# A change to a kernel

A Trainium2 kernel in raw Bass. Each change is traced through the code before it is run; then its result is given, and at the end why.

## The inputs

From the reference program:

~~~python
D_MODEL = 2048
BATCH = 1
SEQ = 256
DEPTH = 1
PLE_DIM = 256
EPS = 1e-6
GM_CHUNK = 128
GM_GROUP_DIM = 128
GM_GROUPS = D_MODEL // 256
GM_WIDTH = GM_GROUPS * GM_GROUP_DIM
DN_HEAD_DIM = 128
DN_HEADS = D_MODEL // DN_HEAD_DIM
DN_WIDTH = DN_HEADS * DN_HEAD_DIM
DN_CONV = 4
DN_CHUNK = 64
D_FF = ((-(-(8 * D_MODEL) // 3) + 255) // 256) * 256
IN_SIZES = (2 * GM_WIDTH, 3 * DN_WIDTH, DN_WIDTH, DN_HEADS, DN_HEADS, 2 * D_MODEL)
IN_WIDTH = sum(IN_SIZES)
IN_SPLIT_POINTS = tuple(int(c) for c in np.cumsum(IN_SIZES)[:-1])
kernel_name = "hybrid_gmlp_gated_deltanet_block"
~~~

The reference program's inputs, by name, type and shape:

~~~text
x: float32 [1, 256, 2048]
p: float32 [1, 1, 256, 256]
norm_mix: float32 [1, 2048]
w_in: float32 [1, 2048, 14368]
gm_v_norm: float32 [1, 1024]
gm_w_s: float32 [1, 8, 128, 128]
gm_b_s: float32 [1, 8, 128]
dn_conv_w: float32 [1, 4, 6144]
dn_a_log: float32 [1, 16]
dn_dt_bias: float32 [1, 16]
dn_out_norm: float32 [1, 128]
w_branch_a: float32 [1, 1024, 2048]
w_branch_b: float32 [1, 2048, 2048]
w_out: float32 [1, 2048, 2048]
norm_ffn: float32 [1, 2048]
w_gate_up: float32 [1, 2048, 11264]
w_down: float32 [1, 5632, 2048]
ple_norm: float32 [1, 2048]
w_ple_gate: float32 [1, 2048, 2048]
w_ple_proj: float32 [1, 256, 2048]
norm_final: float32 [2048]
~~~

## The kernel

This version passes the check below. Parts that the changes do not touch are left out, as marked.

~~~python
import numpy as np
import concourse.bass as bass
from concourse import mybir
F32 = mybir.dt.float32
F32R = mybir.dt.float32r
ACT = mybir.ActivationFunctionType
ALU = mybir.AluOpType
ds = bass.ds
P = 128
SEQ = 256
D = 2048
TILES = SEQ // P
KD = D // P
HEADS = 16
GROUP = 4
NGROUPS = HEADS // GROUP
GM = 1024
GMT = GM // P
FF = 5632
KF = FF // P
PLE = 256
COLS = 256
WIDE = 512
HALF_K = 4
WIDE_K = 2
RING = 4
# ... lines 27 to 29 left out
HID = D // P // HALF_K
HGM = GM // P // HALF_K
HFF = KF // HALF_K
HWIDE = D // P // WIDE_K
GH = 8 * HID
NB = D // COLS
FB = FF // COLS
BLK_U, BLK_V, BLK_Q, BLK_K, BLK_DV, BLK_Z, BLK_GA, BLK_GB = 0, 2, 4, 8, 12, 16, 20, 24
# ... lines 38 to 44 stand in the diff
_h, _u = 0, [0, 0]
for _name, _n, _per, _uses in PLAN:
    H0[_name], PER[_name], U0[_name] = _h, _per, (tuple(_u), _uses)
    _h += _n * _per
# ... lines 49 to 55 stand in the diff
    return H0[phase] + PER[phase] * i + n
def use_of(phase, i, buf, n):
    base, per = U0[phase]
    return base[buf] + per[buf] * i + n
def build(nc, win, wba, wa, wb, wo, wgu, wd, wpg, wpp, xT_d, pT_d, cols_d, hv_d, gmw_d, gmb_d, fin_d, out_d):
# ... lines 61 to 70 left out
    def sem(name):
        return nc.alloc_semaphore(name)
# ... lines 73 to 75 left out
    xT = at("xT", [P, KD, SEQ], F32)
    ax = at("ax", [P, KD, 2, SEQ], F32R)
# ... lines 78 to 80 left out
    def shared(name, shape, dt, kib):
        return at(name, shape, dt, offset=region + int(kib * 1024))
# ... lines 83 to 100 left out
    vnew = shared("vnew", [P, 8, P], F32, 74)
    p32 = shared("p32", [P, 8, 32], F32, 78)
# ... lines 103 to 109 stand in the diff
    gmb = shared("gmb", [P, GMT, P], F32, 36)
    ytmp = shared("ytmp", [P, GMT, SEQ], F32, 16)
# ... lines 112 to 119 left out
    yahi, yalo = ya[:, :, 0], ya[:, :, 1]
# ... lines 121 to 137 left out
    rcol = at("rcol", [P, TILES], F32)
# ... lines 139 to 143 left out
    vsum = at("vsum", [P, 2, TILES], F32)
    vrms = at("vrms", [P, TILES], F32)
    sqsum = at("sqsum", [P, 2, SEQ], F32)
    t = [at(f"t{n}", [P, GROUP, SEQ], F32) for n in range(3)]
    praw = t[1][:, 0:PLE // P]
# ... lines 149 to 153 left out
    phi, plo = px[:, :, 0], px[:, :, 1]
    acc = [nc.alloc_psum_tensor(f"acc{n}", [P, 2, WIDE], F32) for n in range(2)]
# ... lines 156 to 159 left out
    accv = [a[:].rearrange("p m (q n) -> p m q n", q=2) for a in acc]
    spare = [x[:].rearrange("p m (q n) -> p m q n", q=2) for x in ps]
    psv = [heads(x, SEQ) for x in psf]
    psq = [heads(x, P) for x in psf]
# ... lines 164 to 171 stand in the diff
    x0_sq, x0_hi, x0_lo = sem("x0_sq"), sem("x0_hi"), sem("x0_lo")
    ba_out, rcol_out, rcol_done = sem("ba_out"), sem("rcol_out"), sem("rcol_done")
# ... lines 174 to 179 left out
    qk_len, qk_mean, k_inv, k_rooted, k_diag_done, k_rows_out = (sem("qk_len"), sem("qk_mean"), sem("k_inv"), sem("k_rooted"),
                                                                 sem("k_diag_done"), sem("k_rows_out"))
    k_normed, diff_done, decay_done, qdec_done = sem("k_normed"), sem("diff_done"), sem("decay_done"), sem("qdec_done")
    gram_m_out, gram_q_out, negm_done, qkT_done = sem("gram_m_out"), sem("gram_q_out"), sem("negm_done"), sem("qkT_done")
# ... lines 184 to 188 left out
    delta_out, delta_act, delta_dve = sem("delta_out"), sem("delta_act"), sem("delta_dve")
    o_len, o_mean, o_root, o_diag, o_rows, ps_free = (sem("o_len"), sem("o_mean"), sem("o_root"), sem("o_diag"), sem("o_rows"),
                                                      sem("ps_free"))
    o_gained, diagT_in, eye_made, diag_turned = sem("o_gained"), sem("diagT_in"), sem("eye_made"), sem("diag_turned")
    gm_masked, v_gelu, v_mean, v_root, v_normed = sem("gm_masked"), sem("v_gelu"), sem("v_mean"), sem("v_root"), sem("v_normed")
    u_scaled, u_gelu, sv_out, sv_biased, ya_dve, ya_hi, ya_lo = (sem("u_scaled"), sem("u_gelu"), sem("sv_out"), sem("sv_biased"),
                                                               sem("ya_dve"), sem("ya_hi"), sem("ya_lo"))
    z_scaled, z_silu, yb_hi, yb_lo = sem("z_scaled"), sem("z_silu"), sem("yb_hi"), sem("yb_lo")
    gate_scaled, gate_sig, mix_prod, mix_hi, mix_lo = sem("gate_scaled"), sem("gate_sig"), sem("mix_prod"), sem("mix_hi"), sem("mix_lo")
    res = [{k: sem(f"{k}{n}") for k in ("xh", "x", "sq", "gain", "added", "hi", "lo")} for n in range(2)]
    ff_scaled, ff_silu, ff_gate, ff_prod, ff_hi, ff_lo = (sem("ff_scaled"), sem("ff_silu"), sem("ff_gate"), sem("ff_prod"),
                                                        sem("ff_hi"), sem("ff_lo"))
    p_in, p_hi, p_lo, pw_done = sem("p_in"), sem("p_hi"), sem("p_lo"), sem("pw_done")
# ... lines 202 to 210 left out
    def load_half(sp, src, row, h, n):
        if not (isinstance(h, int) and h < RING):
            sp.wait_ge(lo_done, h - RING + 1)
        sp.dma_start(raw[:, n % RING], src[ds(row, P), :].rearrange("p (k n) -> p k n", k=HALF_K)).then_inc(raw_in[n % RING], 16)
    def split_hi(act, phase, i, n):
        h, s = half_of(phase, i, n + LEAD), (n + LEAD) % RING
        if isinstance(h, int) and h >= TOTAL:
            return
        act.wait_ge(raw_in[s], i * (16 * PER[phase] // RING) + 16 * (H0[phase] // RING + (n + LEAD) // RING + 1))
        if not (isinstance(h, int) and h < RING):
            act.wait_ge(half_used, h - RING + 1)
        nc.scalar.activation(whi[:, s], raw[:, s], ACT.Copy).then_inc(hi_done, 1)
    def split_lo(dve, phase, i, n):
        h, s = half_of(phase, i, n + LEAD), (n + LEAD) % RING
        if isinstance(h, int) and h >= TOTAL:
            return
        dve.wait_ge(hi_done, h + 1)
        nc.vector.tensor_tensor(wlo[:, s], raw[:, s], whi[:, s].bitcast(F32), ALU.subtract).then_inc(lo_done, 1)
    whi_w = whi[:].rearrange("p s (k a) n -> p s k (a n)", k=WIDE_K)
    wlo_w = wlo[:].rearrange("p s (k a) n -> p s k (a n)", k=WIDE_K)
    def times_high(o, s, kt, m, x, k, begin):
        nc.tensor.matmul(o, whi[:, s, kt, m * P:(m + 1) * P], x[:, k].rearrange("p q n -> p (q n)"), start=begin, stop=False,
                         skip_group_check=True)
    def times_low(o, s, kt, m, x, k, end):
        return nc.tensor.matmul(o[:, 0:SEQ], wlo[:, s, kt, m * P:(m + 1) * P], x[:, k, 0], start=False, stop=end,
                                skip_group_check=True)
# ... lines 237 to 252 stand in the diff
                for m in range(2):
                    times_high(acc[buf][:, m], s, kt, m, x, HALF_K * h + kt, first and kt == 0)
            pe.wait_ge(lo_done, half_of(phase, i, n) + 1)
            for kt in range(HALF_K):
                for m in range(2):
                    mm = times_low(acc[buf][:, m], s, kt, m, x, HALF_K * h + kt, last and kt == HALF_K - 1)
        mm.then_inc(half_used, 1)
    def acc_free(pe, phase, i, buf, n):
        u = use_of(phase, i, buf, n)
        if not (isinstance(u, int) and u == 0):
            pe.wait_ge(acc_read[buf], u)
    def acc_full(eng, phase, i, end):
        eng.wait_ge(half_used, half_of(phase, i, end))
# ... lines 266 to 273 left out
    def carry_wait(eng):
        eng.sem_inc(waits_carried, 1)
# ... lines 276 to 279 left out
    def piece(ap, j):
# ... lines 281 to 311 stand in the diff
                                               (wa, 0, HGM, 2 * HID), (wb, 0, HID, 2 * HID + HGM)):
                        for n in range(halves):
                            load_half(sp, w, (row + (2 * i + b) * halves + n) * P, half_of("mix", i, MIX * b + n0 + n), MIX * b + n0 + n)
            with sp.Fori(0, 2) as i:
# ... lines 316 to 339 left out
        def _(pool):
# ... lines 341 to 398 left out
            pool.wait_ge(vT_out, NGROUPS)
            pool.dma_start(gmw[:], gmw_d).then_inc(gm_in, 16)
            pool.wait_ge(k_rows_out, NGROUPS)
            pool.dma_start(praw, pT_d).then_inc(p_in, 16)
            pool.wait_ge(delta_out, 5 * NGROUPS - 1)
            pool.dma_start(gmb[:].rearrange("p g n -> p (g n)"), gmb_d.to_broadcast([P, GM])).then_inc(gm_bias_in, 16)
# ... lines 405 to 410 stand in the diff
                g.memset(sqsum[:], 0.0).then_inc(s["added"], 1)
                pool.wait_ge(s["added"], 1)
                with pool.Fori(0, 2) as i:
                    for q in range(4):
                        pool.wait_ge(s["sq"], 4 * i + q + 1)
                        g.tensor_tensor(sqsum[:], sqsum[:], piece(t[1], q % 2), ALU.add).then_inc(s["added"], 1)
                        pool.wait_ge(s["added"], 4 * i + q + 2)
            residual(0)
            with pool.Fori(0, FB // 2) as i:
                for j in range(2):
                    pool.wait_ge(ff_silu, 2 * i + j + 1)
                    g.tensor_tensor(piece(t[1], j), piece(t[0], j), over(R[:], 2), ALU.mult).then_inc(ff_gate, 1)
# ... lines 423 to 440 left out
        def _(pe):
            mm = nc.tensor.matmul
            def gemm(phase, i, n0, halves, buf, use, x, rows=False, after=None):
                acc_free(pe, phase, i, buf, use)
                for n in range(halves):
                    use_half(pe, phase, i, n0 + n, buf, n == 0, n == halves - 1, n, x, rows)
                    if after and n in after:
                        after[n]()
# ... lines 449 to 452 left out
            def beta_a():
                pe.wait_ge(wba_scaled, 1)
                for k in range(KD):
                    last = mm(psf[1][0:48, 0:SEQ], wba_sb[:, k], xT[:, k], start=(k == 0), stop=(k == KD - 1))
                last.then_inc(ba_out, 1)
                pe.wait_ge(r_done, 1)
                for m in range(TILES):
                    last = mm(psf[0][:, WIDE + m:WIDE + m + 1], R[0:1, m * P:(m + 1) * P], ones[0:1, 0:1], start=True, stop=True)
                last.then_inc(rcol_out, 1)
# ... lines 462 to 472 left out
            def x_part(c):
                return lambda: pe.wait_ge(x0_lo, c + 1)
# ... lines 475 to 580 left out
            def second_tile(d):
# ... lines 582 to 585 left out
                last.then_inc(delta_out, 1)
            def outputs(d):
                pe.wait_ge(delta_act, 3 * d + 2)
                pe.wait_ge(qdec_done, d + 1)
# ... lines 590 to 593 left out
                last.then_inc(delta_out, 1)
# ... lines 595 to 599 left out
            def o_row(d):
                pe.wait_ge(o_diag, d + 1)
# ... lines 602 to 608 stand in the diff
                def put(n, f, *a):
                    if n0 <= n < n0 + width:
                        steps.setdefault(n - n0, []).append(lambda: f(*a))
                if d is not None:
# ... lines 613 to 630 stand in the diff
                pe.wait_ge(v_normed, TILES)
                pe.wait_ge(gm_masked, 1)
                pe.wait_ge(ps_free, NGROUPS + 1)
                for x in range(GMT):
                    for m in range(TILES):
                        last = mm(psv[x // 4][:, x % 4, m * P:(m + 1) * P], vg[:, m, x * P:(x + 1) * P], gmw[:, x], start=True, stop=True)
# ... lines 637 to 655 stand in the diff
            for b in range(4):
                gemm("out", 0, b * HID, HID, b % 2, b // 2, mx, after={2: operand_ready(mix_lo, 8)} if b == 0 else None)
            with pe.Fori(1, 2) as i:
# ... lines 659 to 669 left out
            def turn_x(part):
                pe.wait_ge(res[1]["x"], 4 * part + 4)
# ... lines 672 to 729 left out
        def _(act):
            f = nc.scalar.activation
            def split(phase, i, a, b):
                for n in range(a, b):
                    split_hi(act, phase, i, n)
            def root(n):
                act.wait_ge(mean_inv, 2 * n + 2)
                f(R[:], Rt[:], ACT.Sqrt).then_inc(r_done, 1)
            def low_part(phase, i, end, buf, dst):
                acc_full(act, phase, i, end)
                f(dst, accv[buf][:, :, 1], ACT.Copy).then_inc(low_taken, 1)
# ... lines 741 to 745 left out
                low_part("qkvz", g, (7 + b) * HID, b, tiles(oT, 2 * g + b))
# ... lines 747 to 756 left out
            def silu_z0(g):
                silu_z(0, g)
            def silu_z1(g):
# ... lines 760 to 779 stand in the diff
                act.wait_ge(conv_silu, 2 * g + p + 1)
                f(t[c][:], conv[c][:], ACT.Square).then_inc(qk_sq, 1)
            def silu_k(g):
                silu_qk(1, 0, g)
            def silu_q(g):
                silu_qk(0, 1, g)
            def k_root(d):
                act.wait_ge(k_inv, d + 1)
                f(length[:, 1], length[:, 1], ACT.Sqrt).then_inc(k_rooted, 1)
            def g_exp(d):
                rows_in(act, d)
                f(vnew[:, 4:8], gb[:, :, P:SEQ], ACT.Exp).then_inc(exp_done, 1)
            def g_store(g):
                act.wait_ge(ba_dve, 7)
                carry_wait(act)
                act.dma_start(scratch_g, bg[32:48, :]).then_inc(g_stored, 16)
            def g_load(g):
                act.wait_ge(g_stored, 16)
                carry_wait(act)
                load_rows(act, 0, g_first_in)
            def decay_m(d):
                act.wait_ge(diff_done, 2 * d + 1)
                f(negm[:], negm[:], ACT.Exp, scale=-1.0).then_inc(decay_done, 1)
            def decay_q(d):
                act.wait_ge(diff_done, 2 * d + 2)
                f(qkT[:], qkT[:], ACT.Exp).then_inc(decay_done, 1)
            def silu_v(d):
# ... lines 807 to 831 left out
            def store_m(g):
# ... lines 833 to 837 left out
            def load_m(g):
# ... lines 839 to 849 left out
            def load_diag(d):
                act.wait_ge(x_stored, 64 * (d + 1))
                carry_wait(act)
# ... lines 853 to 860 stand in the diff
                act.wait_ge(ba_dve, 1)
                f(bg[0:16, :], g1[0:16, :], ACT.Sigmoid).then_inc(ba_act, 1)
                f(hv[32:48, 2:3], hv[32:48, 1:2], ACT.Exp).then_inc(ba_act, 1)
                act.wait_ge(ba_dve, 3)
                f(g2[32:48, :], g2[32:48, :], ACT.Exp, scale=-1.0).then_inc(ba_act, 1)
                act.wait_ge(ba_act, 3)
                f(g2[32:48, :], g2[32:48, :], ACT.Ln, bias=1.0).then_inc(ba_act, 1)
            def tails():
                act.wait_ge(ba_dve, 7)
                f(bg[64:80, 0:P], bg[32:48, 0:P], ACT.Exp, bias=bg[32:48, P - 1:P], scale=-1.0).then_inc(ba_act, 1)
# ... lines 871 to 893 stand in the diff
                        block_part((n // HID - 1) % 8, g if n else g - 1)
                    split_hi(act, "qkvz", g, n)
                    for stage in START.get(n, ()) if n < 5 else ():
                        stage(g)
                    for stage in FINISH.get(n, ()):
# ... lines 899 to 968 stand in the diff
                    for b in range(4):
                        split(phase, i, b * halves, (b + 1) * halves)
                        act.wait_ge(s["gain"], 4 * i + b + 1)
                        f(tiles(ahi, 4 * i + b), piece(t[0], b % 2), ACT.Copy).then_inc(s["hi"], 1)
                        act.wait_ge(s["added"], 1 + 4 * i + (0, 0, 1, 2)[b])
                        f(piece(t[1], b % 2), tiles(xT, 4 * i + b), ACT.Square).then_inc(s["sq"], 1)
            residual(0, "out", HID)
            def ffn(i, first=False):
                for b in range(2):
# ... lines 978 to 984 left out
                    f(piece(t[0], b), piece(t[0], b), ACT.Silu).then_inc(ff_silu, 1)
# ... lines 986 to 1030 left out
            for m in range(TILES):
# ... lines 1032 to 1039 left out
                f(xtok[:, m, OUT_ACT], xtok[:, m, OUT_ACT], ACT.Copy, scale=xroot[:, m:m + 1]).then_inc(out_act, 1)
# ... lines 1041 to 1045 left out
        def _(dve):
            v = nc.vector
            def split(phase, i, a, b):
                for n in range(a, b):
                    split_lo(dve, phase, i, n)
            def mean(n):
                dve.wait_ge(sq_summed, n + 1)
                v.tensor_scalar(Rt[:], psf[0][:, 0:SEQ], 1.0 / D, EPS, ALU.mult, ALU.add).then_inc(mean_inv, 1)
                dve.wait_ge(mean_inv, 2 * n + 1)
# ... lines 1055 to 1061 stand in the diff
                ins.then_inc(x0_lo, 1)
# ... lines 1063 to 1070 stand in the diff
                dve.wait_ge(part_summed, E0[phase] + n + 1)
                dve.sem_inc(acc_read[buf], 1)
            def evac(p, g):
                dst = piece(pre, p % 2)[:, :, 4:] if p < 6 else tiles(oT, 2 * g + p - 6)
                sum_parts("qkvz", 8 * g + p, p % 2, dst)
            def scale_z(p, g):
                z = tiles(oT, 2 * g + p - 6)
                v.tensor_tensor(z, z, over(R[:], 2), ALU.mult).then_inc(z_scaled, 1)
            def scale_pre(p, g):
                x = piece(pre, p % 2)[:, :, 4:]
                v.tensor_tensor(x, x, over(R[:], 2), ALU.mult).then_inc(pre_done, 1)
# ... lines 1082 to 1095 left out
            def conv_a(c, p):
                return lambda g: convolve(c, p, g, 0)
            def conv_b(c, p):
                return lambda g: convolve(c, p, g, 1)
# ... lines 1100 to 1190 left out
            def norm_o(d):
                dve.wait_ge(o_gained, d + 1)
                dve.wait_ge(o_rows, d + 1)
                o = oT[:, ds(GROUP * d, GROUP)]
# ... lines 1195 to 1216 stand in the diff
                dve.wait_ge(ba_dve, 1)
                v.tensor_scalar(g1[32:48, :], g1[32:48, :], hv[32:48, 0:1], None, ALU.add).then_inc(ba_dve, 1)
                dve.wait_ge(ba_dve, 2)
                v.scalar_tensor_tensor(g2[32:48, :], g1[32:48, :], -1.0, g1[32:48, :], ALU.mult, ALU.max).then_inc(ba_dve, 1)
                dve.wait_ge(rcol_out, 1)
                v.tensor_copy(rcol[:], psf[0][:, WIDE:WIDE + TILES]).then_inc(rcol_done, 1)
            def sum_g():
# ... lines 1224 to 1231 left out
            def tok_copy():
# ... lines 1233 to 1237 left out
                v.tensor_scalar(tok[:, 4], tok[:, 0], -1.0, None, ALU.mult).then_inc(tok_done, 1)
                dve.wait_ge(tok_eg, 1)
# ... lines 1240 to 1272 stand in the diff
                dve.wait_ge(v_mean, 1)
                v.tensor_scalar(vrms[:], vrms[:], 1.0 / GM, EPS, ALU.mult, ALU.add).then_inc(v_mean, 1)
                dve.wait_ge(v_mean, 2)
                v.reciprocal(vrms[:], vrms[:]).then_inc(v_mean, 1)
            def v_scale():
# ... lines 1278 to 1285 stand in the diff
                                ALU.subtract).then_inc(yb_lo, 1)
            def sv_bias():
                dve.wait_ge(sv_out, 1)
                dve.wait_ge(gm_bias_in, 16)
                for x in range(GMT):
                    ins = v.scalar_tensor_tensor(ytmp[:, x].rearrange("p (m t) -> p m t", m=TILES),
                                                 psv[x // 4][:, x % 4].rearrange("p (m t) -> p m t", m=TILES), cols[:, C_GMV + x:C_GMV + x + 1],
                                                 over(gmb[:, x], TILES), ALU.mult, ALU.add)
                ins.then_inc(sv_biased, 1)
# ... lines 1295 to 1343 stand in the diff
                    for b in range(4):
                        split(phase, i, b * halves, (b + 1) * halves)
                        acc_full(dve, phase, i, (b + 1) * halves)
                        q = 4 * i + b
                        x, part = tiles(xT, q), accv[b % 2]
                        v.tensor_tensor(x, part[:, :, 0], x, ALU.add).then_inc(s["xh"], 1)
                        dve.wait_ge(s["xh"], q + 1)
                        v.tensor_tensor(x, part[:, :, 1], x, ALU.add).then_inc(s["x"], 1)
                        dve.wait_ge(s["x"], q + 1)
# ... lines 1353 to 1358 stand in the diff
                    n, q, gate, up = 2 * b * HID, 2 * i + b, piece(t[0], b), piece(t[2], b)
                    split("ffn", i, n, n + HID)
                    sum_parts("ffn", 2 * q, 0, gate)
                    if first and b == 0:
                        split("ffn", i, HID, HID + 2)
                        mean(1)
                        dve.wait_ge(r_done, 2)
# ... lines 1366 to 1369 left out
                    v.tensor_tensor(up, up, piece(t[1], b), ALU.mult).then_inc(ff_prod, 1)
# ... lines 1371 to 1464 left out
~~~

## The check

Each version is built for the chip and then run in the instruction-level simulator with its race detector on. The run must end, and the outputs must be finite and agree with the reference within bounds. A version can fail by a data race, a semaphore race, a deadlock, NaN or inf, wrong values, a read of memory that it has not written, or a refusal by the build. The simulator fills memory that was never written with NaN and refuses most reads of bytes that still belong to an earlier tile.

## Change 1, to the kernel above

~~~diff
--- before.py
+++ after.py
@@ -38,7 +38,7 @@
 C_MIX, C_FFN, C_PLE, C_GMV, C_DNO, C_CONV = 0, 16, 32, 48, 56, 57
 NCOL = C_CONV + 4 * 48
 MIX = 3 * HID + HGM
-PLAN = [("qkvz", NGROUPS, GH, (4, 4)), ("uv", 1, 2 * HWIDE + 4 * HID, (3, 3)),
+PLAN = [("v", 1, 2 * HWIDE, (1, 1)), ("qkvz", NGROUPS, GH, (4, 4)), ("u", 1, 4 * HID, (2, 2)),
         ("mix", NB // 2, 2 * MIX, (4, 4)), ("out", 2, 4 * HID, (2, 2)), ("ffn", FB // 2, 4 * HID, (2, 2)),
         ("down", 2, 4 * HFF, (2, 2)), ("proj", 1, 4, (2, 2)), ("ple", 1, 3 * HWIDE + 2 * HID, (3, 2))]
 H0, PER, U0 = {}, {}, {}
@@ -49,7 +49,7 @@
     _u = [_u[0] + _n * _uses[0], _u[1] + _n * _uses[1]]
 TOTAL = _h
 E0, _e = {}, 0
-for _name, _n in (("qkvz", 8 * NGROUPS), ("uv", 4), ("mix", 4 * NB), ("ffn", 2 * FB)):
+for _name, _n in (("qkvz", 8 * NGROUPS), ("u", 4), ("mix", 4 * NB), ("ffn", 2 * FB)):
     E0[_name] = _e
     _e += _n
 def half_of(phase, i, n):
@@ -103,7 +103,7 @@
     p64 = shared("p64", [64, 8, 64], F32, 79)
     nwT = shared("nwT", [P, GROUP, P], F32, 81)
     state = shared("state", [P, GROUP, P], F32, 83)
-    vg = shared("vg", [P, TILES, GM], F32, 16)
+    vg = xT[:].rearrange("p k n -> p (k n)")[:, 0:TILES * GM].rearrange("p (m n) -> p m n", m=TILES)
     uT = shared("uT", [P, GMT, SEQ], F32, 28)
     gb = shared("gb", [P, GROUP, SEQ], F32, 28)
     gmw = shared("gmw", [P, GMT, P], F32, 24)
@@ -164,8 +164,9 @@
     raw_in = [sem(f"raw_in{n}") for n in range(RING)]
     hi_done, lo_done, half_used = sem("hi_done"), sem("lo_done"), sem("half_used")
     acc_read = [sem(f"acc_read{n}") for n in range(2)]
-    cols_in, x_in, ba_in, gm_in, gm_bias_in = (sem("cols_in"), [sem(f"x_in{n}") for n in range(4)], sem("ba_in"), sem("gm_in"),
+    cols_in, x_in, ba_in, gm_in, gm_bias_in = (sem("cols_in"), [sem(f"x_in{n}") for n in range(5)], sem("ba_in"), sem("gm_in"),
                                                 sem("gm_bias_in"))
+    x_again = sem("x_again")
     pool_step, waits_carried = sem("pool_step"), sem("waits_carried")
     consts_made, wba_scaled = sem("consts_made"), sem("wba_scaled")
     sq_added, sq_summed, mean_inv, r_done = sem("sq_added"), sem("sq_summed"), sem("mean_inv"), sem("r_done")
@@ -237,16 +238,17 @@
     def use_half(pe, phase, i, n, buf, first, last, h, x, rows=False):
         s = n % RING
         if rows:
+            pe.wait_ge(hi_done, half_of(phase, i, n) + 1)
+            for kt in range(WIDE_K):
+                for m in range(TILES):
+                    for q in range(2):
+                        nc.tensor.matmul(acc[buf][:, m], x[:, WIDE_K * h + kt, q, m * P:(m + 1) * P], whi_w[:, s, kt],
+                                         start=first and kt == 0 and q == 0, stop=False, skip_group_check=True)
             pe.wait_ge(lo_done, half_of(phase, i, n) + 1)
             for kt in range(WIDE_K):
-                k = WIDE_K * h + kt
-                begin, end = first and kt == 0, last and kt == WIDE_K - 1
-                for m in range(TILES):
-                    xh, xl = x[:, k, 0, m * P:(m + 1) * P], x[:, k, 1, m * P:(m + 1) * P]
-                    o = acc[buf][:, m]
-                    nc.tensor.matmul(o, xh, whi_w[:, s, kt], start=begin, stop=False, skip_group_check=True)
-                    nc.tensor.matmul(o, xh, wlo_w[:, s, kt], start=False, stop=False, skip_group_check=True)
-                    mm = nc.tensor.matmul(o, xl, whi_w[:, s, kt], start=False, stop=end, skip_group_check=True)
+                for m in range(TILES):
+                    mm = nc.tensor.matmul(acc[buf][:, m], x[:, WIDE_K * h + kt, 0, m * P:(m + 1) * P], wlo_w[:, s, kt],
+                                          start=False, stop=last and kt == WIDE_K - 1, skip_group_check=True)
         else:
             pe.wait_ge(hi_done, half_of(phase, i, n) + 1)
             for kt in range(HALF_K):
@@ -281,31 +283,29 @@
         return ap[:, 2 * j:2 * j + 2]
     def tiles(ap, blk):
         return ap[:, ds(2 * blk, 2)]
+    X_PARTS = (slice(0, 2), slice(2, 4), slice(4, 8), slice(8, 12), slice(12, 16))
     with nc.Block() as block:
         @block.sync
         def _(sp):
             sp.dma_start(cols[:], cols_d).then_inc(cols_in, 16)
-            for c in range(4):
-                sp.dma_start(xT[:, 4 * c:4 * c + 4], xT_d[:, 4 * c:4 * c + 4]).then_inc(x_in[c], 16)
-                load_half(sp, win, (BLK_K * HWIDE + c) * P, c, c)
+            for c, part in enumerate(X_PARTS):
+                sp.dma_start(xT[:, part], xT_d[:, part]).then_inc(x_in[c], 16)
+                if c < RING:
+                    load_half(sp, win, (BLK_V * HWIDE + c) * P, c, c)
             sp.dma_start(wba_sb[:], wba).then_inc(ba_in, 16)
             sp.dma_start(hv[32:48, 0:2], hv_d).then_inc(ba_in, 16)
             def w_in_block(phase, i, blk, n0, skip=0):
                 for n in range(skip, HWIDE):
                     load_half(sp, win, (blk * HWIDE + n) * P, half_of(phase, i, n0 + n), n0 + n)
-            w_in_block("qkvz", 0, BLK_K, 0, RING)
-            w_in_block("qkvz", 0, BLK_Q, HWIDE)
-            w_in_block("qkvz", 0, BLK_DV, 2 * HWIDE)
-            w_in_block("qkvz", 0, BLK_Z, 3 * HWIDE)
-            with sp.Fori(1, NGROUPS) as g:
+            w_in_block("v", 0, BLK_V, 0, RING)
+            w_in_block("v", 0, BLK_V + 1, HWIDE)
+            with sp.Fori(0, NGROUPS) as g:
                 w_in_block("qkvz", g, BLK_K + g, 0)
                 w_in_block("qkvz", g, BLK_Q + g, HWIDE)
                 w_in_block("qkvz", g, BLK_DV + g, 2 * HWIDE)
                 w_in_block("qkvz", g, BLK_Z + g, 3 * HWIDE)
-            w_in_block("uv", 0, BLK_V, 0)
-            w_in_block("uv", 0, BLK_V + 1, HWIDE)
-            w_in_block("uv", 0, BLK_U, 2 * HWIDE)
-            w_in_block("uv", 0, BLK_U + 1, 3 * HWIDE)
+            w_in_block("u", 0, BLK_U, 0)
+            w_in_block("u", 0, BLK_U + 1, HWIDE)
             with sp.Fori(0, NB // 2) as i:
                 for b in range(2):
                     for w, row, halves, n0 in ((win, BLK_GA * HWIDE, HID, 0), (win, BLK_GB * HWIDE, HID, HID),
@@ -405,6 +405,8 @@
             pool.wait_ge(gm_in, 16)
             g.affine_select(out=gmw[:], in_=gmw[:], compare_op=ALU.is_ge, fill=0.0, base=0,
                             pattern=[[0, GMT], [1, P]], channel_multiplier=-1).then_inc(gm_masked, 1)
+            pool.wait_ge(sv_out, 1)
+            pool.dma_start(xT[:], xT_d).then_inc(x_again, 16)
             def residual(n):
                 s = res[n]
                 pool.wait_ge(sq_summed, n + 1)
@@ -602,7 +604,6 @@
                 rows(t[2], o_rows)
             FINISH = {5: merge32_a, 6: merge32_b, 7: merge64_a, 8: merge64_b, 9: first_tile, 10: carry,
                       11: second_tile, 12: outputs, 13: o_columns, 14: o_row}
-            FIRST = {12: k_columns, 13: k_rows, 17: gram_m, 19: transpose_k, 22: q_gram_columns, 26: transpose_v}
             START = {11: k_columns, 12: k_rows, 14: gram_m, 17: transpose_k, 21: q_gram_columns, 26: transpose_v}
             def stages(d, g, n0, width):
                 steps = {}
@@ -613,18 +614,17 @@
                     for n, f in FINISH.items():
                         put(n, f, d)
                 if g is not None:
-                    for n, f in (FIRST if isinstance(g, int) else START).items():
+                    for n, f in START.items():
                         put(n, f, g)
                 return steps
-            def group(g, d, extra={}):
+            def group(g, d):
                 for p in range(8):
                     after = {n: (lambda fs: lambda: [f() for f in fs])(fs) for n, fs in stages(d, g, p * HID, HID).items()}
-                    for n, f in extra.items():
-                        if p * HID <= n < (p + 1) * HID:
-                            n -= p * HID
-                            after[n] = (lambda a, b: lambda: (a(), b()))(after[n], f) if n in after else f
                     gemm("qkvz", g, p * HID, HID, p % 2, p // 2, ax, after=after)
-            group(0, None, extra={0: x_part(1), 1: x_part(2), 2: x_part(3), 5: first_sum, 6: beta_a, 15: tok_columns})
+            gemm("v", 0, 0, HWIDE, 0, 0, ax, rows=True,
+                 after={0: x_part(1), 1: x_part(2), 3: x_part(3), 5: x_part(4), 6: first_sum, 7: beta_a})
+            gemm("v", 0, HWIDE, HWIDE, 1, 0, ax, rows=True, after={7: tok_columns})
+            group(0, None)
             with pe.Fori(1, NGROUPS) as g:
                 group(g, g - 1)
             def spatial():
@@ -637,19 +637,19 @@
                 last.then_inc(sv_out, 1)
             def last_steps(n0, width):
                 return {n: (lambda fs: lambda: [f() for f in fs])(fs) for n, fs in stages(NGROUPS - 1, None, n0, width).items()}
-            for p in range(2):
-                gemm("uv", 0, p * HWIDE, HWIDE, p, 0, ax, rows=True, after=last_steps(p * HWIDE, HWIDE))
             for p in range(4):
-                n0 = 2 * HWIDE + p * HID
-                gemm("uv", 0, n0, HID, p % 2, 1 + p // 2, ax, after={0: spatial} if p == 3 else last_steps(n0, HID))
-            with pe.Fori(0, NB // 2) as i:
+                gemm("u", 0, p * HID, HID, p % 2, p // 2, ax, after=last_steps(p * HID, HID))
+            def mix(i, after=None):
                 for b in range(2):
-                    gemm("mix", i, MIX * b, HID, 0, 2 * b, ax)
+                    gemm("mix", i, MIX * b, HID, 0, 2 * b, ax, after=after if b == 0 else None)
                     gemm("mix", i, MIX * b + HID, HID, 1, 2 * b, ax)
                     pe.wait_ge(ya_lo, 2)
                     gemm("mix", i, MIX * b + 2 * HID, HGM, 0, 2 * b + 1, ya)
                     pe.wait_ge(yb_lo, NGROUPS)
                     gemm("mix", i, MIX * b + 2 * HID + HGM, HID, 1, 2 * b + 1, yb)
+            mix(0, after={1: spatial})
+            with pe.Fori(1, NB // 2) as i:
+                mix(i)
             def operand_ready(done, last):
                 return lambda: pe.wait_ge(done, last)
             pe.wait_ge(mix_lo, 6)
@@ -760,20 +760,17 @@
                 silu_z(1, g)
             def x_hi(c):
                 act.wait_ge(x_in[c], 16)
-                for k in range(4 * c, 4 * c + 4):
+                for k in range(X_PARTS[c].start, X_PARTS[c].stop):
                     f(ahi[:, k], xT[:, k], ACT.Copy, scale=cols[:, C_MIX + k:C_MIX + k + 1]).then_inc(x0_hi, 1)
             def x_square(q):
-                act.wait_ge(x_in[q // 2], 16)
+                act.wait_ge(x_in[q if q < 2 else q // 2 + 1], 16)
                 if q >= 2:
                     act.wait_ge(sq_added, q - 1)
                 f(piece(t[1], q % 2), xT[:, 2 * q:2 * q + 2], ACT.Square).then_inc(x0_sq, 1)
             act.wait_ge(cols_in, 16)
             for n in range(-LEAD, 0):
                 x_hi(n + LEAD)
-                split_hi(act, "qkvz", 0, n)
-            x_hi(3)
-            x_square(0)
-            x_square(1)
+                split_hi(act, "v", 0, n)
             def silu_qk(c, p, g):
                 act.wait_ge(conv_done, 12 * g + 4 * (p + 1))
                 f(conv[c][:], conv[c][:], ACT.Silu).then_inc(conv_silu, 1)
@@ -853,8 +850,6 @@
                 act.dma_start(diagT[:], scratch_x.rearrange("x a c q i -> (a c q) x i")).then_inc(diagT_in, 16)
             FINISH = {1: (silu_z1,), 2: (store_x,), 3: (load_diag,), 6: (copy_p32,), 7: (copy_inv,), 10: (copy_v0,), 12: (copy_v1,),
                       13: (square_o,), 14: (o_rt,)}
-            FIRST = {11: (silu_k,), 13: (k_root,), 14: (g_store,), 16: (g_load,), 18: (decay_m,), 20: (store_m,), 21: (load_m, silu_q),
-                     23: (g_exp, decay_q), 25: (silu_v,), 29: (silu_z0,)}
             START = {10: (silu_k,), 11: (decay_m,), 12: (k_root,), 15: (store_m,), 16: (load_m,), 18: (silu_q,),
                      20: (g_exp, decay_q), 25: (silu_v,), 29: (silu_z0,)}
             def beta_g():
@@ -871,23 +866,51 @@
             def tok_exp():
                 act.wait_ge(tok_done, 2)
                 f(tok[:, 3], tok[:, 1], ACT.Exp).then_inc(tok_eg, 1)
+            def v_block(b):
+                acc_full(act, "v", 0, HWIDE * (b + 1))
+                if b == 0:
+                    act.wait_ge(rcol_done, 1)
+                for m in range(TILES):
+                    x = f(vg[:, m, WIDE * b:WIDE * (b + 1)], acc[b][:, m], ACT.Gelu, scale=rcol[:, m:m + 1])
+                    x.then_inc(v_gelu, 1)
+                    if m == TILES - 1:
+                        act.wait_ge(v_gelu, 4 * b + 3)
+                        act.sem_inc(acc_read[b], 1)
+                    else:
+                        act.wait_ge(v_gelu, 4 * b + 2 * m + 1)
+                    f(t[2][:, 0:2].rearrange("p a n -> p (a n)"), vg[:, m, WIDE * b:WIDE * (b + 1)], ACT.Square,
+                      accum_out=vsum[:, b, m:m + 1]).then_inc(v_gelu, 1)
+                    act.wait_ge(v_gelu, 4 * b + 2 * m + 2)
+            for n in range(2 * HWIDE):
+                split_hi(act, "v", 0, n)
+                if n < 2:
+                    x_hi(n + 3)
+                if 2 <= n < 6:
+                    x_square(2 * n - 4)
+                    x_square(2 * n - 3)
+                if n == 7:
+                    root(0)
+                if n == 11:
+                    v_block(0)
+                if n == 12:
+                    beta_g()
+                if n == 15:
+                    tails()
+                    g_store(0)
             for n in range(GH):
                 if n % HID == 0 and n > 0:
                     block_part(n // HID - 1, 0)
                 split_hi(act, "qkvz", 0, n)
-                if n < 3:
-                    x_square(2 * n + 2)
-                    x_square(2 * n + 3)
-                if n == 6:
-                    root(0)
-                if n == 14:
-                    tails()
-                if n == 15:
+                if n == 0:
                     tok_exp()
-                for stage in FIRST.get(n, ()):
+                    v_block(1)
+                if n == 1:
+                    g_load(0)
+                if n == 3:
+                    act.wait_ge(v_mean, 3)
+                    f(vrms[:], vrms[:], ACT.Sqrt).then_inc(v_root, 1)
+                for stage in START.get(n, ()):
                     stage(0)
-                if n == 11:
-                    beta_g()
             with act.Fori(1, NGROUPS) as g:
                 for n in range(GH):
                     if n % HID == 0:
@@ -899,70 +922,61 @@
                         stage(g - 1)
                     for stage in START.get(n, ()) if n >= 5 else ():
                         stage(g)
-            def v_block(b):
-                acc_full(act, "uv", 0, HWIDE * (b + 1))
-                if b == 0:
-                    act.wait_ge(qdec_done, NGROUPS)
-                    act.wait_ge(gram_q_out, NGROUPS)
-                for m in range(TILES):
-                    x = f(vg[:, m, WIDE * b:WIDE * (b + 1)], acc[b][:, m], ACT.Gelu, scale=rcol[:, m:m + 1])
-                    x.then_inc(v_gelu, 1)
-                    if m == TILES - 1:
-                        act.wait_ge(v_gelu, 4 * b + 3)
-                        act.sem_inc(acc_read[b], 1)
-                    else:
-                        act.wait_ge(v_gelu, 4 * b + 2 * m + 1)
-                    f(t[2][:, 0:2].rearrange("p a n -> p (a n)"), vg[:, m, WIDE * b:WIDE * (b + 1)], ACT.Square,
-                      accum_out=vsum[:, b, m:m + 1]).then_inc(v_gelu, 1)
-                    act.wait_ge(v_gelu, 4 * b + 2 * m + 2)
             def u_block(b):
                 act.wait_ge(u_scaled, b + 1)
                 f(tiles(uT, b), piece(t[0], b % 2), ACT.Gelu).then_inc(u_gelu, 1)
             def yb_high(d):
-                act.wait_ge(ps_free, NGROUPS + 1)
+                act.wait_ge(delta_out, 5 * NGROUPS)
+                if d == NGROUPS - 1:
+                    act.wait_ge(ps_free, NGROUPS + 1)
                 f(ybhi[:, 4 * d:4 * d + 4], oT[:, 4 * d:4 * d + 4], ACT.Copy).then_inc(yb_hi, 1)
             def u_part(b):
-                act.wait_ge(ps_free, NGROUPS + 1)
-                low_part("uv", 0, 2 * HWIDE + (b + 1) * HID, b % 2, piece(t[0], b % 2))
-            for n in range(PER["uv"]):
+                act.wait_ge(qk_mean, 2 * NGROUPS)
+                act.wait_ge(gram_q_out, NGROUPS)
+                low_part("u", 0, (b + 1) * HID, b % 2, piece(t[0], b % 2))
+            def ya_high(j):
+                act.wait_ge(ya_dve, j + 1)
+                f(yahi[:, 4 * j:4 * j + 4], ytmp[:, 4 * j:4 * j + 4], ACT.Copy).then_inc(ya_hi, 1)
+            for n in range(PER["u"]):
                 if n == 0:
                     block_part(7, NGROUPS - 1)
-                if n in (20, 24, 28):
-                    u_part(n // 4 - 5)
-                split_hi(act, "uv", 0, n)
+                if n in (4, 8, 12):
+                    u_part(n // 4 - 1)
+                split_hi(act, "u", 0, n)
                 for stage in FINISH.get(n, ()):
                     stage(NGROUPS - 1)
-                if n in (7, 15):
-                    v_block(n // 8)
-                if n in (19, 21, 23, 25):
-                    yb_high((n - 19) // 2)
-                if n == 18:
-                    act.wait_ge(v_mean, 3)
-                    f(vrms[:], vrms[:], ACT.Sqrt).then_inc(v_root, 1)
-                if n in (20, 24, 28):
-                    u_block(n // 4 - 5)
-            u_part(3)
-            u_block(3)
-            for j in range(2):
-                act.wait_ge(ya_dve, j + 1)
-                f(yahi[:, 4 * j:4 * j + 4], ytmp[:, 4 * j:4 * j + 4], ACT.Copy).then_inc(ya_hi, 1)
-            act.wait_ge(p_in, 16)
-            f(phi, praw, ACT.Copy).then_inc(p_hi, 1)
-            with act.Fori(0, NB // 2) as i:
+                if n in (4, 8, 12):
+                    u_block(n // 4 - 1)
+                if n == 9:
+                    act.wait_ge(p_in, 16)
+                    f(phi, praw, ACT.Copy).then_inc(p_hi, 1)
+            YS = {0: (lambda: yb_high(0),), 1: (lambda: yb_high(1),), 2: (lambda: yb_high(2),), 3: (lambda: yb_high(3),),
+                  5: (lambda: ya_high(0),), 6: (lambda: ya_high(1),)}
+            def mix(i, extra={}):
+                def split_mix(a, b):
+                    for n in range(a, b):
+                        split_hi(act, "mix", i, n)
+                        for stage in extra.get(n, ()):
+                            stage()
                 for b in range(2):
                     for j in range(2):
-                        split("mix", i, MIX * b + j * HID, MIX * b + (j + 1) * HID)
+                        split_mix(MIX * b + j * HID, MIX * b + (j + 1) * HID)
                         low_part("mix", i, MIX * b + (j + 1) * HID, j, piece(t[j], b))
                         act.wait_ge(gate_scaled, 4 * i + 2 * b + j + 1)
                         f(piece(t[j], b), piece(t[j], b), ACT.Sigmoid).then_inc(gate_sig, 1)
                     n = MIX * b + 2 * HID + HGM
-                    split("mix", i, n - HGM, n)
+                    split_mix(n - HGM, n)
                     low_part("mix", i, n, 0, piece(t[2], b))
-                    split("mix", i, n, n + HID)
+                    split_mix(n, n + HID)
                     act.wait_ge(mix_prod, 6 * i + 3 * b + 1)
                     low_part("mix", i, n + HID, 1, piece(t[0], b))
                     act.wait_ge(mix_prod, 6 * i + 3 * b + 3)
                     f(tiles(mhi, 2 * i + b), piece(t[2], b), ACT.Copy).then_inc(mix_hi, 1)
+            u_part(3)
+            u_block(3)
+            mix(0, YS)
+            with act.Fori(1, NB // 2) as i:
+                mix(i)
             def residual(n, phase, halves):
                 s = res[n]
                 with act.Fori(0, 2) as i:
@@ -1055,7 +1069,7 @@
                 v.reciprocal(Rt[:], Rt[:]).then_inc(mean_inv, 1)
             def x_lo(c):
                 dve.wait_ge(x_in[c], 16)
-                for k in range(4 * c, 4 * c + 4):
+                for k in range(X_PARTS[c].start, X_PARTS[c].stop):
                     dve.wait_ge(x0_hi, k + 1)
                     ins = v.scalar_tensor_tensor(alo[:, k], xT[:, k], cols[:, C_MIX + k:C_MIX + k + 1], ahi[:, k].bitcast(F32),
                                                  ALU.mult, ALU.subtract)
@@ -1063,8 +1077,7 @@
             dve.wait_ge(cols_in, 16)
             for n in range(-LEAD, 0):
                 x_lo(n + LEAD)
-                split_lo(dve, "qkvz", 0, n)
-            x_lo(3)
+                split_lo(dve, "v", 0, n)
             def sum_parts(phase, n, buf, dst):
                 dve.wait_ge(low_taken, E0[phase] + n + 1)
                 v.tensor_tensor(dst, accv[buf][:, :, 0], dst, ALU.add).then_inc(part_summed, 1)
@@ -1195,22 +1208,18 @@
                 v.tensor_tensor(o, o, psv[0], ALU.mult).then_inc(ps_free, 1)
             FINISH = {5: (turn_diag,), 7: (copy_invT32,), 8: (copy_p64,),
                       9: (copy_invT64,), 10: (copy_nwT,), 11: (copy_state,), 13: (o_gain,), 14: (o_inv, o_diagonal), 15: (norm_o,)}
-            FIRST = {13: (k_mean, k_diag), 14: (norm_k,), 18: (diff_m,), 19: (make_negm,), 21: (scale_k, diff_q),
-                     23: (q_mean,), 25: (make_qkT,), 26: (decay_q,), 27: (scale_v,)}
             START = {10: (diff_m,), 12: (k_mean, k_diag), 13: (norm_k,), 15: (make_negm,), 17: (diff_q,),
                      18: (scale_k,), 22: (q_mean, decay_q), 25: (make_qkT,), 27: (scale_v,)}
-            FIRST_CONV = {8: conv_a(1, 0), 9: conv_b(1, 0), 15: conv_a(0, 1), 17: conv_b(0, 1), 22: conv_a(2, 2), 24: conv_b(2, 2)}
             CONV = {5: conv_a(1, 0), 8: conv_b(1, 0), 14: conv_a(0, 1), 16: conv_b(0, 1), 21: conv_a(2, 2), 24: conv_b(2, 2)}
             def steps(n, d, g):
                 if g is not None:
-                    for stage in (FIRST if isinstance(g, int) else START).get(n, ()):
+                    for stage in START.get(n, ()):
                         stage(g)
                 if d is not None:
                     for stage in FINISH.get(n, ()):
                         stage(d)
-                conv_at = FIRST_CONV if isinstance(g, int) else CONV
-                if g is not None and n in conv_at:
-                    conv_at[n](g)
+                if g is not None and n in CONV:
+                    CONV[n](g)
             def beta_a():
                 dve.wait_ge(ba_out, 1)
                 v.tensor_tensor(g1[:], psf[1][0:48, 0:SEQ], R[0:48, :], ALU.mult).then_inc(ba_dve, 1)
@@ -1240,33 +1249,6 @@
                 v.tensor_tensor(tok[:, 3], tok[:, 3], tok[:, 0], ALU.mult).then_inc(tok_done, 1)
                 dve.wait_ge(tok_done, 5)
                 dve.sem_inc(ps_free, 1)
-            for n in range(GH):
-                split_lo(dve, "qkvz", 0, n)
-                if n == 6:
-                    mean(0)
-                if n == 7:
-                    dve.wait_ge(r_done, 1)
-                    scale_pre(0, 0)
-                if n == 10:
-                    beta_a()
-                if n == 15:
-                    tok_copy()
-                steps(n, None, 0)
-                if n == 13:
-                    sum_g()
-                if n % HID == HID - 1:
-                    evac(n // HID, 0)
-                    if n >= 6 * HID:
-                        scale_z(n // HID, 0)
-                    elif n >= HID:
-                        scale_pre(n // HID, 0)
-            with dve.Fori(1, NGROUPS) as g:
-                for n in range(GH):
-                    split_lo(dve, "qkvz", g, n)
-                    steps(n, g - 1, g)
-                    if n % HID == HID - 1:
-                        evac(n // HID, g)
-                        (scale_z if n >= 6 * HID else scale_pre)(n // HID, g)
             def v_norm():
                 dve.wait_ge(v_gelu, 8)
                 v.tensor_tensor(vrms[:], vsum[:, 0], vsum[:, 1], ALU.add).then_inc(v_mean, 1)
@@ -1278,8 +1260,37 @@
                 dve.wait_ge(v_root, 1)
                 for m in range(TILES):
                     v.tensor_scalar(vg[:, m], vg[:, m], vrms[:, m:m + 1], None, ALU.mult).then_inc(v_normed, 1)
+            for n in range(2 * HWIDE):
+                split_lo(dve, "v", 0, n)
+                if n < 2:
+                    x_lo(n + 3)
+                if n == 7:
+                    mean(0)
+                if n == 9:
+                    beta_a()
+                if n == 14:
+                    sum_g()
+            for n in range(GH):
+                split_lo(dve, "qkvz", 0, n)
+                if n == 1:
+                    tok_copy()
+                if n == 2:
+                    v_norm()
+                if n == 4:
+                    v_scale()
+                steps(n, None, 0)
+                if n % HID == HID - 1:
+                    evac(n // HID, 0)
+                    (scale_z if n >= 6 * HID else scale_pre)(n // HID, 0)
+            with dve.Fori(1, NGROUPS) as g:
+                for n in range(GH):
+                    split_lo(dve, "qkvz", g, n)
+                    steps(n, g - 1, g)
+                    if n % HID == HID - 1:
+                        evac(n // HID, g)
+                        (scale_z if n >= 6 * HID else scale_pre)(n // HID, g)
             def u_block(b):
-                times_row("uv", b, b % 2, piece(t[0], b % 2), u_scaled)
+                times_row("u", b, b % 2, piece(t[0], b % 2), u_scaled)
             def yb_low(d):
                 dve.wait_ge(yb_hi, d + 1)
                 v.tensor_tensor(yblo[:, 4 * d:4 * d + 4], oT[:, 4 * d:4 * d + 4], ybhi[:, 4 * d:4 * d + 4].bitcast(F32),
@@ -1295,49 +1306,53 @@
             def times_row(phase, n, buf, dst, scaled):
                 sum_parts(phase, n, buf, dst)
                 v.tensor_tensor(dst, dst, over(R[:], 2), ALU.mult).then_inc(scaled, 1)
-            for n in range(PER["uv"]):
-                split_lo(dve, "uv", 0, n)
-                steps(n, NGROUPS - 1, None)
-                if n == 16:
-                    v_norm()
-                if n == 19:
-                    v_scale()
-                if n in (19, 23, 27):
-                    u_block(n // 4 - 4)
-                if n in (20, 22, 24, 26):
-                    yb_low((n - 20) // 2)
-                if n == 29:
-                    sv_bias()
-            u_block(3)
-            dve.wait_ge(sv_biased, 1)
-            for j in range(2):
+            def ya_mult(j):
+                if j == 0:
+                    dve.wait_ge(sv_biased, 1)
                 dve.wait_ge(u_gelu, 2 * j + 2)
                 v.tensor_tensor(ytmp[:, 4 * j:4 * j + 4], ytmp[:, 4 * j:4 * j + 4], uT[:, 4 * j:4 * j + 4], ALU.mult).then_inc(ya_dve, 1)
-            for j in range(2):
+            def ya_low(j):
                 dve.wait_ge(ya_hi, j + 1)
                 v.tensor_tensor(yalo[:, 4 * j:4 * j + 4], ytmp[:, 4 * j:4 * j + 4], yahi[:, 4 * j:4 * j + 4].bitcast(F32), ALU.subtract).then_inc(ya_lo, 1)
-            dve.wait_ge(p_hi, 1)
-            v.tensor_tensor(plo, praw, phi.bitcast(F32), ALU.subtract).then_inc(p_lo, 1)
+            for n in range(PER["u"]):
+                split_lo(dve, "u", 0, n)
+                steps(n, NGROUPS - 1, None)
+                if n in (3, 7, 11):
+                    u_block(n // 4)
+                if n == 10:
+                    dve.wait_ge(p_hi, 1)
+                    v.tensor_tensor(plo, praw, phi.bitcast(F32), ALU.subtract).then_inc(p_lo, 1)
+            u_block(3)
+            YS = {1: (lambda: yb_low(0),), 2: (lambda: yb_low(1), sv_bias), 3: (lambda: ya_mult(0), lambda: ya_mult(1)),
+                  4: (lambda: yb_low(2),), 5: (lambda: ya_low(0),), 6: (lambda: ya_low(1),), 7: (lambda: yb_low(3),)}
             def take_lo(hi, lo, src, blk, done, signal):
                 dve.wait_ge(done, blk + 1)
                 v.tensor_tensor(tiles(lo, blk), src, tiles(hi, blk).bitcast(F32), ALU.subtract).then_inc(signal, 1)
-            with dve.Fori(0, NB // 2) as i:
+            def mix(i, extra={}):
+                def split_mix(a, b):
+                    for n in range(a, b):
+                        split_lo(dve, "mix", i, n)
+                        for stage in extra.get(n, ()):
+                            stage()
                 for b in range(2):
                     n, blk = MIX * b, 2 * i + b
                     for j in range(2):
-                        split("mix", i, n + j * HID, n + (j + 1) * HID)
+                        split_mix(n + j * HID, n + (j + 1) * HID)
                         times_row("mix", 4 * blk + j, j, piece(t[j], b), gate_scaled)
-                    split("mix", i, n + 2 * HID, n + 2 * HID + HGM)
+                    split_mix(n + 2 * HID, n + 2 * HID + HGM)
                     sum_parts("mix", 4 * blk + 2, 0, piece(t[2], b))
                     dve.wait_ge(gate_sig, 2 * blk + 1)
                     v.tensor_tensor(piece(t[2], b), piece(t[2], b), piece(t[0], b), ALU.mult).then_inc(mix_prod, 1)
-                    split("mix", i, n + 2 * HID + HGM, n + MIX)
+                    split_mix(n + 2 * HID + HGM, n + MIX)
                     sum_parts("mix", 4 * blk + 3, 1, piece(t[0], b))
                     dve.wait_ge(gate_sig, 2 * blk + 2)
                     v.tensor_tensor(piece(t[1], b), piece(t[0], b), piece(t[1], b), ALU.mult).then_inc(mix_prod, 1)
                     dve.wait_ge(mix_prod, 3 * blk + 2)
                     v.tensor_tensor(piece(t[2], b), piece(t[2], b), piece(t[1], b), ALU.add).then_inc(mix_prod, 1)
                     take_lo(mhi, mlo, piece(t[2], b), blk, mix_hi, mix_lo)
+            mix(0, YS)
+            with dve.Fori(1, NB // 2) as i:
+                mix(i)
             def residual(n, phase, halves, gain):
                 s = res[n]
                 with dve.Fori(0, 2) as i:
@@ -1353,6 +1368,7 @@
                         dve.sem_inc(acc_read[b % 2], 1)
                         v.tensor_tensor(piece(t[0], b % 2), x, bc(cols[:, ds(gain + 2 * q, 2)], SEQ), ALU.mult).then_inc(s["gain"], 1)
                         take_lo(ahi, alo, piece(t[0], b % 2), q, s["hi"], s["lo"])
+            dve.wait_ge(x_again, 16)
             residual(0, "out", HID, C_FFN)
             def ffn(i, first=False):
                 for b in range(2):
~~~

### Trace

1. The hunks, in order.
 - `PLAN`: "uv" splits into "v" (16 halves, first, one use per buffer) and "u" (16 halves, after "qkvz").
 - `E0`: "uv" becomes "u".
 - `vg`: moves from the shared region to the first 2*1024 elements of `xT`, which are k-tiles 0 to 7.
 - Semaphores: `x_in` grows to five, and `x_again` is new.
 - `use_half` rows: the high products come before the `lo_done` wait, the low products after it.
 - `sync`: `X_PARTS`, five loads of x, and the weight order v, qkvz, u.
 - `pool`: reloads `xT` after `sv_out`.
 - `tensor`: `FIRST` goes; the v gemms run first with `first_sum`, `beta_a` and `tok_columns`; `spatial` moves into mix trip 0.
 - `scalar`: v loop, `v_block`, new places for `root`, `beta_g`, `tails`, `tok_exp`, `g_store`, `g_load`; u loop; mix peeled.
 - `vector`: `mean`, `beta_a`, `sum_g`, `tok_copy`, `v_norm`, `v_scale` get new places; u loop; mix peeled; wait on `x_again`.

2. Indices of the plan. HID=4, HWIDE=8, HGM=2, GH=32, MIX=14. H0: v=0, qkvz=16, u=16+4*32=144, mix=160. All three new starts are multiples of RING=4, so slot `n % RING` and the `raw_in` count `H0[phase] // RING` agree. LEAD is on a line left out, but the passing preamble runs `x_hi(n + LEAD)` over `range(-LEAD, 0)` and then `x_hi(3)` for four parts, so LEAD=3. The new `x_hi(n + 3)` for n=0,1 covers parts 3 and 4. This closes.

3. First halves of v. Half 0 reads k-tiles 0 and 1 (part 0), half 1 reads 2 and 3 (part 1, after `x_part(1)`), half 2 reads 4 and 5 (part 2, after half 1), half 4 reads 8 and 9 (part 3), half 6 reads 12 and 13 (part 4, after half 5). Does half 0 read `alo` before DVE writes it? The high product now waits only for `hi_done`, yet the q=1 operand is the low part. The first qkvz half of the passing code read `x[:, k]` with both q after the same wait. A wait for part 0 would stand in a line left out, so this is not settled on the printed text.

4. Accumulators. v uses count 0 on both buffers, so `acc_free` waits for nothing. qkvz p=0 has use base 1 and waits `acc_read[0]` for 1, which `v_block(0)` gives. p=1 waits `acc_read[1]` for 1, which `v_block(1)` gives. `v_block(0)` reads `acc[0]` while TensorE writes `acc[1]`, a different tensor and bank. Closed.

5. `vg` over `xT`. Could Gelu overwrite x before its readers finish? `v_block(0)` waits `rcol_done`, raised by DVE after `rcol_out`, which PE raises after the `xT` matmuls of `beta_a`. DVE's `x_lo` instructions precede `rcol_done` in DVE's strict FIFO, and `ba_out` follows `x_part(4)` on PE. ACT's own reads are covered by the same `rcol_done` wait: DVE waits for `x0_hi` in `x_lo`, and PE's `first_sum`, which waits for the squares, comes before `rcol_out`. The printed readers are covered.

6. DVE's removed `dve.wait_ge(r_done, 1)`. `beta_a` on DVE reads `R` at n=9 after `ba_out`, and PE raises `ba_out` before it waits for `r_done`. Does anything else order `R`? `split_lo(dve, "v", 0, 9)` waits `hi_done` for 13, which comes from ACT's `split_hi` at n=9, issued behind `root(0)` at n=7. The Trainium skill gives ScalarE a strict FIFO, and `x_lo` likewise signals only its last instruction. That closes it.

7. The v loop on ACT and DVE. At n=7 ACT's `split_hi` needs `half_used` 7; `root(0)` then needs `mean(0)`. DVE reaches `mean(0)` after `hi_done` 11, which ACT gave at n=7 before `root`. `first_sum` on PE follows half 6. At n=11 `v_block(0)` needs `rcol_done`, from DVE n=9, which needs `hi_done` 13, given at ACT n=9. At n=15 `tails` needs `ba_dve` 7; `sum_g` at DVE n=14 needs `hi_done` 18, given at ACT n=14. In each pair the DVE position is no later than the ACT position, so the waits resolve.

8. The first qkvz trip. ACT's lines are `split_hi(act, "qkvz", 0, n)`, then `if n == 0: tok_exp(); v_block(1)`. DVE's are `split_lo(dve, "qkvz", 0, n)`, then `if n == 1: tok_copy()`. Here DVE's position is later than ACT's. Do they still meet?
 - `hi_done` so far: 3 from the preamble, 16 from the v loop, 1 from qkvz n=0. Total 20.
 - ACT enters `tok_exp`: `act.wait_ge(tok_done, 2)`.
 - DVE at n=0: h = 16+0+3 = 19, waits `hi_done` 20, passes. `steps(0, None, 0)` has no entry at 0.
 - DVE at n=1: h = 16+1+3 = 20, waits `hi_done` 21.
 - The 21st increment is ACT's `split_hi` at qkvz n=1, behind `tok_exp`.
 - `tok_copy` stands behind that `split_lo`.

9. Could `tok_done` reach 2 elsewhere? The printed increments are in `tok_copy`, whose last wait is `tok_done` 5. Its first lines are left out, but `tok_columns` on PE runs only after half 15 of v, and its PSUM result is evacuated by `tok_copy`. After DVE n=14 of v only `split_lo` calls precede it. `sum_g` counts `ba_dve` up to 7 and runs before `tok_columns`, so it cannot handle that result. In the passing code both calls stood at n=15, behind the matching splits, which fits this reading. ACT waits for DVE's `tok_copy`; DVE waits for ACT's next split. The cycle closes on every schedule.

10. Can PE break it? PE can use qkvz halves whose high parts exist (up to 19), and then stalls for more. It increments neither `hi_done` nor `tok_done`. The wait in `tok_exp` blocks the whole ACT queue, so `v_block(1)` is also never reached, and PE's p=1 would lack `acc_read[1]`.

11. Later places, briefly. `v_norm` at DVE n=2 needs `v_gelu` 8 from `v_block(1)`, and ACT n=3 needs `v_mean` 3 from DVE n=2; that pairing would be consistent. The reload of `xT` waits `sv_out`, after the last `vg` read by PE, and DVE waits `x_again` before residual 0. `p_hi` is given at ACT u n=9 and taken at DVE n=10, in order.

12. Weighing. Step 3 stays open on an omitted line, and the passing code had the same need. Step 8 is certain: `tok_exp` sits one trip ahead of `tok_copy`, and DVE's lead split for that trip needs ACT's next trip. The forecast is a deadlock early in the first qkvz group, with ACT at `tok_done` 2 and DVE at `hi_done` 21.

Verdict before the run: it deadlocks (chance of passing: 4 in 100).

### Result

The version deadlocked.

~~~text
DeadlockException: Deadlock detected!
simulate(): machine quiescent with 18 timeline(s) still parked — deadlock:
  core 0 I-11529: parked on SemWait { wait: SyncWait { sync_type: semaphore, id: 104, ant_name: Some("hi_done"), wait_mode: sem_ge_imm, wait_value: Some(21), wait_reg: None }, receive_overhead_ns: 7 }
  core 0 I-14111: parked on SemWait { wait: SyncWait { sync_type: semaphore, id: 105, ant_name: Some("lo_done"), wait_mode: sem_ge_reg, wait_value: None, wait_reg: Some("SP_tmp_264") }, receive_overhead_ns: 0 }
  core 0 I-2044: parked on SemWait { wait: SyncWait { sync_type: semaphore, id: 169, ant_name: Some("m_in"), wait_mode: sem_ge_reg, wait_value: None, wait_reg: Some("Pool_tmp_2041") }, receive_overhead_ns: 35 }
  core 0 I-2937: parked on SemWait { wait: SyncWait { sync_type: semaphore, id: 108, ant_name: Some("acc_read1"), wait_mode: sem_ge_imm, wait_value: Some(1), wait_reg: None }, receive_overhead_ns: 12 }
[cut]
~~~

## Trying a fix

Step 8 found this: I-11529, parked on `hi_done` 21, matches DVE's `split_lo` before `tok_copy`, while ACT's next split waits behind `tok_exp`. `acc_read1` 1 lacks `v_block(1)`. `tok_copy` must follow the n=0 split, where `hi_done` 20 suffices; ACT's order then stands. The message is cut.

~~~diff
--- before.py
+++ after.py
@@ -1273,5 +1273,5 @@
             for n in range(GH):
                 split_lo(dve, "qkvz", 0, n)
-                if n == 1:
+                if n == 0:
                     tok_copy()
                 if n == 2:
~~~

DVE passes `hi_done` 20 and enters `tok_copy`, so `tok_exp` gets its `tok_done` 2 and answers with `tok_eg`. PE can reach `tok_columns` after v half 15 without a further split. The printed waits of the u loop and mix trip 0 also pair up. The remaining risk is a fault hidden so far: the earlier `START` places in group 0, the gate before `uT` overwrites `gb`, or an overlap on left-out lines. Chance of passing: 71 in 100.

The patched version passed the check.

The pass confirms that `tok_copy` behind the n=0 split opens the cycle, and no second fault showed; the patched version was not run on a chip. It cures the fault and keeps every move of the change. VectorE's split at n=1 now waits behind the token exchange. "`tok_copy` must follow the n=0 split" is too strong: by count, moving `tok_exp()` to ScalarE's n=1 would also do. That was not run.

## Why change 1 failed

The rule comes from the code and the message: neither queue passes an unmet wait, so a call that waits on the other engine may not stand ahead of a split that the other engine needs before it can answer. The printed part of the message shows VectorE's and TensorE's waits; that ScalarE stood in `tok_exp` at `tok_done` 2 is read from the code, and the passing patch bears it out. In the kernel before the change `tok_copy()` and `tok_exp()` both stood at n=15, each behind its own split. A chip would hang too. The Trainium skill lists an unsatisfiable set of semaphore waits as a cause of kernel hangs.

The trace in hindsight. The forecast was right, by the right cause; step 8 decided it.

One detail in step 10 is false: TensorE "then stalls for more". Halves up to 19 have both high and low parts, so the first "qkvz" block can finish; the next wait is `acc_free` on `acc_read[1]` for 1.

Step 9 rested on left-out lines of `tok_copy()`; both results support its reading. Step 3 stayed open on a left-out wait. The patched version keeps those lines, so the simulator found no fault there; LEAD=3 in step 2 is confirmed by the printed 21.

To carry over. When calls are moved between two engines' loops that feed each other through a lead split, count the producer's increments at the trip where the consumer's call stands. Here a call waiting on the other engine had to stand behind every split that the other engine needs before it can answer.
